# A change to a kernel

A Trainium2 kernel in raw Bass. Each change is traced through the code before it is run; then its result is given, and at the end why.

## The inputs

From the reference program:

~~~python
D_MODEL = 1024
BATCH = 1
SEQ = 1024
DEPTH = 1
SB_HEADS = 8
SB_HEAD_DIM = D_MODEL // SB_HEADS
SB_WIDTH = SB_HEADS * SB_HEAD_DIM
SB_BLOCK = 128
HG_HEADS = 8
HG_KEY_DIM = 128
HG_VAL_DIM = D_MODEL // HG_HEADS
HG_KEY_WIDTH = HG_HEADS * HG_KEY_DIM
HG_VAL_WIDTH = HG_HEADS * HG_VAL_DIM
HG_CHUNK = 64
N_BRANCHES = 2
RMS_EPS = 1e-6
IN_WIDTHS = (SB_WIDTH, SB_WIDTH, SB_WIDTH, SB_WIDTH,
             HG_KEY_WIDTH, HG_KEY_WIDTH, HG_VAL_WIDTH, HG_VAL_WIDTH,
             N_BRANCHES * D_MODEL)
IN_WIDTH = sum(IN_WIDTHS)
kernel_name = "hybrid_stickbreak_hgrn2_gated"
_drawn_inputs = setup_inputs
def setup_inputs(seed: int = 0) -> dict:
    key = jax.random.key(seed)
    ks = jax.random.split(key, 11)
    f32 = jnp.float32
    x = jax.random.normal(ks[0], (BATCH, SEQ, D_MODEL), f32)
    norm_g = 1.0 + 0.02 * jax.random.normal(ks[1], (DEPTH, D_MODEL), f32)
    w_in = jax.random.normal(ks[2], (DEPTH, D_MODEL, IN_WIDTH), f32) * D_MODEL ** -0.5
    b_gate = 0.1 * jax.random.normal(ks[3], (DEPTH, N_BRANCHES * D_MODEL), f32)
    lb_logits = 0.5 * jax.random.normal(ks[4], (DEPTH + 1, HG_HEADS, HG_KEY_DIM), f32)
    hg_norm_g = 1.0 + 0.02 * jax.random.normal(ks[5], (DEPTH, HG_HEADS, HG_VAL_DIM), f32)
    w_sb_proj = jax.random.normal(ks[6], (DEPTH, SB_WIDTH, D_MODEL), f32) * SB_WIDTH ** -0.5
    w_hg_proj = jax.random.normal(ks[7], (DEPTH, HG_VAL_WIDTH, D_MODEL), f32) * HG_VAL_WIDTH ** -0.5
    w_out = jax.random.normal(ks[8], (DEPTH, D_MODEL, D_MODEL), f32) * D_MODEL ** -0.5
    final_norm_g = 1.0 + 0.02 * jax.random.normal(ks[9], (D_MODEL,), f32)
    return {"x": x, "norm_g": norm_g, "w_in": w_in, "b_gate": b_gate, "lb_logits": lb_logits,
            "hg_norm_g": hg_norm_g, "w_sb_proj": w_sb_proj, "w_hg_proj": w_hg_proj,
            "w_out": w_out, "final_norm_g": final_norm_g}
def setup_inputs(seed=0):
    import zlib
    import numpy as np
    out = dict(_drawn_inputs(seed))
    spreads = {}
    factors = {'norm_g': 4.786,
     'b_gate': 4.224,
     'lb_logits': 3.246,
     'hg_norm_g': 8.0,
     'final_norm_g': 2.849}
    for name, (base, spread) in spreads.items():
        noise = np.random.default_rng([zlib.crc32(name.encode()), seed]).standard_normal(out[name].shape)
        drawn = base * np.exp(spread * noise) if base else spread * noise
        out[name] = __import__('jax').numpy.asarray(drawn.astype(out[name].dtype))
    for name, factor in factors.items():
        out[name] = (out[name] * factor).astype(out[name].dtype)
    return out
~~~

## The kernel

This version passes the check below. Parts that the changes do not touch are left out, as marked.

~~~python
from contextlib import ExitStack
import concourse.bass as bass
from concourse import mybir
F32 = mybir.dt.float32
F32R = mybir.dt.float32r
I32 = mybir.dt.int32
ACT = mybir.ActivationFunctionType
ALU = mybir.AluOpType
P = 128
D = 1024
S = 1024
KT = D // P
NT = S // P
HEADS = 8
HALF = S // 2
QUAD = KT // 2
EPS = 1e-6
BELOW_ALL = -1e30
SB_SCALE = float(P) ** -0.5
LEVELS = 7
TAKEN = LEVELS + 4
# ... lines 22 to 26 left out
SB_Q, SB_K, SB_V, SB_Z, HG_Q, HG_F, HG_I, HG_Z, GATES = range(9)
P1, P6, P7, P5, P2, P3, P4 = range(7)
PRODUCTS = 7
# ... lines 30 to 32 left out
SPLIT_ORDER = (P1, P7, P6, P5, P2, P3, P4)
# ... lines 34 to 36 left out
HEAD_PAIRS = ((SB_Q, SB_K), (SB_V, SB_Z), (HG_Q, HG_F), (HG_I, HG_Z))
QK_PAIR, VZ_PAIR, QF_PAIR, IZ_PAIR, GATE_PAIR = range(5)
N_HEAD_PAIRS = HEADS * len(HEAD_PAIRS)
N_GATE_PANELS = 2 * D // P
N_GATE_PAIRS = N_GATE_PANELS // 2
N_PAIRS = N_HEAD_PAIRS + N_GATE_PAIRS
POINTS = 4 * PRODUCTS
PAIR_POINTS = 2 * PRODUCTS
QK_AT = {0: 0, 2: 1, 4: 2, 6: 3, 8: 4, 11: 5, 14: 6, 17: 7}
TURN_AT = {3: (0, 0), 5: (1, 0), 7: (2, 0), 9: (3, 0), 12: (4, 0), 13: (4, 1), 15: (5, 0), 16: (5, 1),
           18: (6, 0), 19: (6, 1), 21: (7, 0), 22: (7, 1)}
# ... lines 48 to 56 stand in the diff
LAST_HG_PANEL = HG_PANEL0 + KT - 1 + 2
NORM_PIECES = [(i, slice(0, D)) for i in range(NT - 1)] + [(NT - 1, slice(0, HALF)), (NT - 1, slice(HALF, D))]
# ... lines 59 to 66 left out
def need(engine, semaphore, value):
    if isinstance(value, int) and value <= 0:
        return
    engine.wait_ge(semaphore, value)
# ... lines 71 to 74 left out
def build(nc, x, norm_g, w_in, b_gate, lb_logits, hg_norm_g, w_sb, w_hg, w_out, final_g, out):
    ctx = ExitStack()
    with ctx:
        def sem(name):
            return ctx.enter_context(nc.semaphore(name))
        KB = 1024
        BLOCK = 4 * KB
        BASE = (nc.sbuf_base + 31) // 32 * 32
        def place(name, offset, free, dt=F32):
            return nc.alloc_sbuf_tensor_at(name, [P] + list(free), dt, offset=BASE + offset)
# ... lines 85 to 88 left out
        raw_a11 = place("raw_a11", P7 * OPERAND + 8 * KB, [QUAD, HALF])
        raw_a22 = place("raw_a22", P6 * OPERAND + 8 * KB, [QUAD, HALF])
        raw_a12 = place("raw_a12", P3 * OPERAND + 8 * KB, [QUAD, HALF])
# ... lines 92 to 97 stand in the diff
        t2 = place("t2", W + 36 * KB, [QUAD, P])
        w_hi = place("w_hi", W + 8 * KB, [4, KT, P], F32R)
        w_lo = place("w_lo", W + 24 * KB, [4, KT, P], F32R)
        REST = W + 38 * KB
        def block_at(i):
            return REST + i * BLOCK + (32 if i > 12 else 0) + (32 if i > 14 else 0)
# ... lines 104 to 110 stand in the diff
        k_raw = place("k_raw", block_at(4), [S])
# ... lines 112 to 120 left out
        i_tok = place("i_tok", block_at(10), [NT, P])
# ... lines 122 to 131 left out
        turn_in = place("turn_in", block_at(15), [S])
        scT = place("scT", block_at(16), [S])
        qk_lo = place("qk_lo", block_at(16), [S], F32R)
        at = block_at(17)
        ident = place("ident", at, [P])
# ... lines 137 to 154 left out
        def own_tile(e, part):
            return block_at(5 + 2 * e + part) if e < 6 else (2 * (e - 6) + part) * BLOCK
        def tiles(name, of, dt=F32):
# ... lines 158 to 164 stand in the diff
        OHG = OPERAND
        ohg_hi = tiles("ohg_hi", lambda e: OHG + 2 * e * BLOCK, F32R)
        ohg_lo = tiles("ohg_lo", lambda e: OHG + (2 * e + 1) * BLOCK, F32R)
# ... lines 168 to 180 left out
        z_d = nc.dram_tensor("z_d", (HEADS, P, S), F32, kind="Internal").ap()
        hz_d = nc.dram_tensor("hz_d", (HEADS, P, S), F32, kind="Internal").ap()
        gate_d = nc.dram_tensor("gate_d", (N_GATE_PANELS, P, S), F32, kind="Internal").ap()
        banks = ctx.enter_context(nc.psum_tensor("banks", [P, 8, HALF], F32))
        pj = [banks[:, 0, :], banks[:, 1, :]]
        hb = banks[:, 4:6, :].rearrange("p a n -> p (a n)")
        turned = banks[:, 6, :]
        attended = banks[:, 7, :]
# ... lines 189 to 203 left out
        s_hi_ready = sem("s_hi_ready")
# ... lines 205 to 210 stand in the diff
        product_done = sem("product_done")
        block_taken = sem("block_taken")
        first_taken = sem("first_taken")
        p1_copied = sem("p1_copied")
        c12_step = sem("c12_step")
        k_hi_ready = sem("k_hi_ready")
# ... lines 217 to 224 stand in the diff
        hq_sig = sem("hq_sig")
        hq_ready = sem("hq_ready")
        tok_done = sem("tok_done")
        tok_ready = sem("tok_ready")
        qk_done = sem("qk_done")
# ... lines 230 to 241 left out
        hs_taken = sem("hs_taken")
# ... lines 243 to 251 left out
        sq_hi_ready = sem("sq_hi_ready")
# ... lines 253 to 266 stand in the diff
        ohg_sig_done = sem("ohg_sig_done")
# ... lines 268 to 289 left out
        stored = sem("stored")
# ... lines 291 to 304 stand in the diff
            return (osb_in[e % 2], 32 * (e // 2 + 1)) if e < KT - 2 else (osb_in[e - 4], 32)
        def ohg_loads(e):
            return ohg_in[e % 2], 32 * (e // 2 + 1)
        def xT_bank(g):
            return banks[:, g if g < KT else 2 + (g - KT) % 6, :]
# ... lines 310 to 319 left out
        def _(sp):
# ... lines 321 to 324 left out
            def load_pair(n, columns):
                if isinstance(n, int) and n == 1:
                    sp.wait_ge(w_ready, PRODUCTS)
                need(sp, raw_sum, 4 * n)
                for i in range(2):
                    sp.dma_start(w_raw[:, i, :, :], by_rows(w_in[0])[:, :, bass.ds(columns[i], P)]).then_inc(w_loaded, 16)
# ... lines 331 to 355 stand in the diff
            def store_gate(g, i):
                sp.wait_ge(gate_made[i], g + 1)
# ... lines 358 to 364 stand in the diff
                             by_rows(source)[:, :, bass.ds(first, P)]).then_inc(panel_loaded[t % 2], 16)
# ... lines 366 to 372 left out
            with nc.allow_non_contiguous_dma(reason="gains and biases, one value to a partition"):
                load_small(lb_in[:, 0, :], lb_logits[0].rearrange("h p -> p h"))
                load_small(lb_in[:, 1, :], lb_logits[1].rearrange("h p -> p h"))
                load_small(hgn[:, :], hg_norm_g[0].rearrange("h p -> p h"))
# ... lines 377 to 405 stand in the diff
            for t in range(KT - 1):
                load_panel(HG_PANEL0 + t, w_hg[0], t * P)
            for e, column in enumerate(OUT_COLUMNS):
# ... lines 409 to 422 left out
        def _(pool):
# ... lines 424 to 458 left out
            def tt(dst, a, b, op):
                return nc.gpsimd.tensor_tensor(dst, a, b, op)
            def split(n, order, s, raw):
# ... lines 462 to 477 stand in the diff
            pool.wait_ge(w_loaded, 32)
            split(0, FIRST_SPLIT_ORDER, P1, raw_block(0, 0))
            split(0, FIRST_SPLIT_ORDER, P2, raw_block(1, 0))
# ... lines 481 to 486 left out
            for i, (dst, s) in enumerate(((raw_a11, P1), (raw_a12, P2))):
                pool.wait_ge(a_ready, QUAD * (i + 1))
                tt(flat(dst), flat(a_hi[s]).bitcast(F32), flat(a_lo[s]).bitcast(F32), ALU.add).then_inc(a_back, 1)
# ... lines 490 to 518 stand in the diff
            for t in range(HG_PANEL0 + KT - 1):
                if t < 2:
                    pool.wait_ge(product_done, PRODUCTS * (N_PAIRS - 1) + (P7 if t == 0 else P2) + 1)
# ... lines 522 to 528 left out
        def _(act):
            def copy(dst, src):
                return nc.scalar.activation(dst, src, ACT.Copy)
            act.wait_ge(const_made, IDENT_MADE)
            nc.scalar.activation(square_dump[:, 0:P], ident[:, :], ACT.Sqrt).then_inc(ss_done, 1)
            def norm_tiles(first, n):
                for i in range(first, first + n):
                    act.wait_ge(x_in[i], 16)
                    act.wait_ge(ss_done, i + 1)
                    nc.scalar.activation(square_dump[:, :], x_tok[:, i, :], ACT.Square,
# ... lines 539 to 546 stand in the diff
            def split_first(s):
# ... lines 548 to 560 stand in the diff
            copy(ident_r[:, :], ident[:, :]).then_inc(rounded, 1)
            split_first(P1)
            split_first(P2)
# ... lines 564 to 573 left out
            for k in range(KT):
# ... lines 575 to 578 left out
                if k >= QUAD:
                    nc.scalar.activation(a_hi[P4][:, k % QUAD, :], xT_bank(g), ACT.Copy,
                                         scale=ng[:, k:k + 1]).then_inc(a_hi_ready, 1)
            for s, raw, sums in ((P5, raw_s1, 1), (P7, raw_a11, 2), (P6, raw_a22, 3), (P3, raw_a12, 4)):
                act.wait_ge(a_sum, sums if s != P3 else 4)
                copy(flat(a_hi[s]), flat(raw)).then_inc(s_hi_ready, 1)
            def take_c11(n, dst):
                copy(halfs(dst, 0), pair_bank(n, P1)).then_inc(first_taken, 1)
            def copy_p1(pair, n):
# ... lines 588 to 600 stand in the diff
            def q_split(h):
# ... lines 602 to 611 stand in the diff
                n = min(4, j + 1 - first)
                act.wait_ge(wtr_done, 12 * h + g + 1)
                need(act, pv_done, 8 * h + j)
# ... lines 615 to 622 stand in the diff
                def keys(t):
                    return t[:, S - n:S].rearrange("p (c m) -> p c m", c=n_banks)
                nc.scalar.activation(keys(beta[j % 2]), score, ACT.Sigmoid, scale=SB_SCALE)
                nc.scalar.activation(keys(kappa[j % 2]), score, ACT.Sigmoid, scale=-SB_SCALE).then_inc(sig_done, 1)
# ... lines 627 to 629 left out
            def attend_hg(a, u):
# ... lines 631 to 644 left out
                if u == 11:
                    act.wait_ge(ho_done, a + 1)
                    for b in range(2):
                        nc.scalar.activation(halfs(scT, b), halfs(hb, b), ACT.Square).then_inc(sq_done, 1)
                        nc.scalar.activation(halfs(sq_hi, b), halfs(hb, b), ACT.Square).then_inc(sq_hi_ready, 1)
# ... lines 650 to 656 stand in the diff
                if i == 2:
                    act.wait_ge(wtr_done, TURNS * h + turn_group(6, 1) + 1)
                nc.scalar.activation(hi[:, :], raw[:, :], ACT.Copy, scale=float(P)).then_inc(part_hi, 1)
            def first_half(h, attend):
                a = h - 1
                for u in range(POINTS):
# ... lines 663 to 670 left out
                    if u == PAIR_POINTS + 9:
                        act.wait_ge(product_done, PRODUCTS * n + P2 + 1)
                        need(act, tok_done, 4 * h)
                        take_c11(pair, turn_in)
                    if u == 12:
# ... lines 676 to 689 stand in the diff
                for u in range(POINTS):
# ... lines 691 to 695 left out
                    if u == 9:
                        act.wait_ge(product_done, PRODUCTS * n + P2 + 1)
                        need(act, hg_stored, 16 * h)
                        take_c11(pair, hq)
                    if u == PAIR_POINTS + 9:
# ... lines 701 to 713 stand in the diff
                        nc.scalar.activation(forget[:, :], forget[:, :], ACT.Sigmoid).then_inc(hf_sig, 1)
                        act.wait_ge(hf_sig, h + 1)
                        nc.scalar.activation(forget[:, :], forget[:, :], ACT.Identity, scale=one_m_lb[:, bass.ds(h, 1)],
                                             bias=lb[:, bass.ds(h, 1)]).then_inc(forget_ready, 1)
# ... lines 718 to 737 left out
            def finish_gate(g):
                act.wait_ge(block_taken, 5 * (N_HEAD_PAIRS + g) + 5)
# ... lines 740 to 746 stand in the diff
            def fetch_ohg(e):
                act.dma_start(ohg_raw[e][:, :], ohg_d[e]).then_inc(ohg_loads(e)[0], 16)
                act.dma_start(z_in[e % 2][:, :], hz_d[e]).then_inc(ohg_loads(e)[0], 16)
# ... lines 750 to 752 left out
            def split_panel(t, hi):
                act.wait_ge(panel_loaded[t % 2], 16 * (t // 2) + 16)
                copy(hi, w_raw[:, t % 2, :, :]).then_inc(panel_hi, 1)
            for g in range(N_GATE_PAIRS):
                n = N_HEAD_PAIRS + g
                done = PRODUCTS * n
                final = g == N_GATE_PAIRS - 1
                for p in range(PAIR_POINTS):
# ... lines 761 to 771 stand in the diff
                        act.wait_ge(product_done, done + P2 + 1)
                        if g == 0:
                            act.wait_ge(z_stored, 16 * 2 * HEADS)
                        else:
                            act.wait_ge(gate_stored[0], 16 * g)
                        make_gate(g, 0, slice(0, HALF), pair_bank(n, P1)).then_inc(first_taken, 1)
# ... lines 778 to 802 stand in the diff
            def fetch_gate(t):
# ... lines 804 to 809 stand in the diff
            fetch_gate(0)
# ... lines 811 to 848 left out
        def _(dve):
            v = nc.vector
            def tt(dst, a, b, op):
                return v.tensor_tensor(dst, a, b, op)
# ... lines 853 to 894 left out
            def take_u2(pair, n):
                dve.wait_ge(p1_copied, n + 1)
                take(n, 0, P6 + 1, u2[:, :], pair_bank(pair, P6), u3[:, :])
            def take_u3(pair, n):
                take(n, 1, P7 + 1, u3[:, :], pair_bank(pair, P7), u2[:, :])
# ... lines 900 to 1008 left out
            def take_level(a, u):
                size = 1 << (u - 1)
                dve.wait_ge(hs_done, TAKEN * a + u + 4)
                dve.wait_ge(decayed, 8 * a + u)
                even, odd = grow(u)
                half = halfs(hb, (u + 1) % 2)
                chunks = scT[:, :].rearrange("p (n t) -> p n t", n=NT)
                if size < 32:
                    dve.wait_ge(const_made, CONSTANTS)
                    dve.wait_ge(hs_taken, TAKEN * a + TAKEN_AT.get(u - 1, 6))
                    for first in range(0, P, 32):
                        rows = slice(first, first + 32)
                        last = v.copy_predicated(chunks[rows, :, rows].rearrange("p n (i two b) -> p n i two b", two=2, b=size)[:, :, :, 1, :],
                                                 level_mask[rows, u - 1, first // 2:first // 2 + 16].bitcast(I32).rearrange("p (i b) -> p i b", b=size)
                                                 .unsqueeze(1).broadcast_to([32, NT, 16 // size, size]),
                                                 half[rows, 0:NT * 16].rearrange("p (n i b) -> p n i b", n=NT, b=size))
                    last.then_inc(hs_taken, TAKEN_AT[u] - TAKEN_AT.get(u - 1, 6))
                multiply_totals(a, u, even, odd)
# ... lines 1027 to 1037 left out
            def take_output(a):
                for b in range(2):
                    dve.wait_ge(sq_hi_ready, 2 * a + b + 1)
# ... lines 1041 to 1051 stand in the diff
                a = h - 1
                qk = pairs[0] == QK_PAIR
                parts = [(pair if pair < GATE_PAIR else i) for i, pair in enumerate(pairs)]
# ... lines 1055 to 1062 left out
                if attend:
                    take_level(a, 4)
                    take_level(a, 5)
                take_c12(pairs[0], n)
# ... lines 1067 to 1098 stand in the diff
                weigh(h, 2)
                take_u3(QF_PAIR, n)
# ... lines 1101 to 1145 left out
            with dve.Fori(0, HEADS - 1) as i:
                first_half(i + 1, 4 * i + 4, (QK_PAIR, VZ_PAIR), True)
# ... lines 1148 to 1156 stand in the diff
            def split_ohg(e):
                raw, z = ohg_raw[e][:, :], z_in[e % 2][:, :]
# ... lines 1159 to 1185 left out
            dve.wait_ge(gate_stored[1], 16)
# ... lines 1187 to 1214 stand in the diff
                dve.wait_ge(panel_done, 2 * t + b + 1)
                dve.wait_ge(gate_loaded[b], 16 * t + 16)
                tt(halfs(y_sum[:, t, :], b), pj[b], gate_in[:, b, :], ALU.mult).then_inc(gated, 1)
# ... lines 1218 to 1254 left out
        def _(pe):
# ... lines 1256 to 1288 left out
            def project(parity, n, p):
# ... lines 1290 to 1292 left out
                last = multiply(pair_bank(parity, s), s, range(2 * (p % 2), 2 * (p % 2) + 2), s <= P5)
                if p % 2 == 1:
# ... lines 1295 to 1305 stand in the diff
                    need(pe, on_done, 2 * h)
# ... lines 1307 to 1309 left out
                for c in range(n_banks):
                    for z, (q, k) in enumerate(((q_hi, k_hi), (q_hi, k_lo), (q_lo, k_hi))):
                        last = mm(banks[:, 4 + c, 0:m], tile(q, j), k[:, c * m:(c + 1) * m], start=z == 0, stop=z == 2)
                        if z == 0 and c == n_banks - 1:
                            mm(banks[:, 4 + c, m - P:m], ident_r[:, :], earlier[:, :], start=False, stop=False, skip_group_check=True)
                last.then_inc(qk_done, 1)
# ... lines 1316 to 1321 stand in the diff
                    last = nc.tensor.transpose(tile(turned, i % 4), beta[j % 2][:, S - n + i * P:S - n + (i + 1) * P], ident[:, :])
                last.then_inc(wtr_done, 1)
# ... lines 1324 to 1332 left out
            def attend_hg(a, u):
# ... lines 1334 to 1382 left out
                if u == 11:
                    pe.wait_ge(state_step, 7 * a + 7)
                    for n in range(NT):
                        last = mm(tile(hb, n), i_tok[:, n, :], tile(scT, n), start=True, stop=n == 0)
                        if n:
                            last = mm(tile(hb, n), tile(hk, n - 1), tile(hq, n), start=False, stop=True)
                    last.then_inc(ho_done, 1)
                if u == 12:
                    pe.wait_ge(sq_split, 2 * a + 2)
                    for b, bank in enumerate((turned, attended)):
# ... lines 1393 to 1413 stand in the diff
                for u in range(POINTS):
# ... lines 1415 to 1417 left out
            def second_half(h):
                for u in range(POINTS):
                    pair = u // PAIR_POINTS + 2
# ... lines 1421 to 1428 stand in the diff
                        scores(h, QK_AT[u])
# ... lines 1430 to 1528 left out
~~~

## The check

Each version is built for the chip and then run in the instruction-level simulator with its race detector on. The run must end, and the outputs must be finite and agree with the reference within bounds. A version can fail by a data race, a semaphore race, a deadlock, NaN or inf, wrong values, a read of memory that it has not written, or a refusal by the build. The simulator fills memory that was never written with NaN and refuses most reads of bytes that still belong to an earlier tile.

## Change 1, to the kernel above

~~~diff
--- before.py
+++ after.py
@@ -48,9 +48,10 @@
 PV_AT = {4: 0, 6: 1, 8: 2, 10: 3, 14: 4, 17: 5, 20: 6, 23: 7}
 FINISH_AT = {10: 0, 23: 1}
 HIGH_AT = {19: 0, 22: 1, 25: 2}
-V_AT = {1: 0, 2: 1}
-I_AT = {4: 0, 5: 1}
-HG_AT = {1: 0, 3: 1, 6: 3, 8: 4, 10: 5, 13: 6, 15: 7, 18: 8, 20: 9, 22: 11, 25: 12}
+V_AT, I_AT = 1, 5
+HG_AT = {1: 0, 3: 1, 6: 3, 9: 4, 12: 5, 14: 6, 17: 7, 19: 8, 21: 9, 24: 11, 27: 12}
+OSB_FETCHED = {1: (0,), 2: (1, 2), 3: (3,), 4: (4,), 5: (5,), 7: (6, 7)}
+OSB_GATED = {2: (0,), 3: (1, 2), 4: (3,), 5: (4,), 6: (5,), 7: (6, 7)}
 HG_PANEL0 = KT
 OUT_PANEL0 = 2 * KT
 OUT_COLUMNS = (2, 3, 0, 1, 4, 5, 6, 7)
@@ -92,6 +93,7 @@
         raw_a21 = place("raw_a21", P3 * OPERAND, [QUAD, HALF])
         W = PRODUCTS * OPERAND
         w_raw = place("w_raw", W, [2, KT, P])
+        w_other = place("w_other", W + 38 * KB + 3 * BLOCK, [2, KT, P])
         b_hi = place("b_hi", W + 8 * KB, [PRODUCTS, QUAD, P], F32R)
         b_lo = place("b_lo", W + 22 * KB, [PRODUCTS, QUAD, P], F32R)
         b_sum = place("b_sum", W + 22 * KB, [PRODUCTS, QUAD, P])
@@ -104,7 +106,6 @@
         u2 = place("u2", block_at(0), [HALF])
         u3 = place("u3", block_at(0) + 2 * KB, [HALF])
         z_out = place("z_out", block_at(1), [S])
-        z_sig = place("z_sig", block_at(13), [S])
         v_tok = place("v_tok", block_at(2), [NT, P])
         k_hi = place("k_hi", block_at(3), [S], F32R)
         k_lo = place("k_lo", block_at(4), [S], F32R)
@@ -158,7 +159,7 @@
             return [place(f"{name}{e}", of(e), [S], dt) for e in range(KT)]
         osb_hi = tiles("osb_hi", lambda e: own_tile(e, 0), F32R)
         osb_lo = tiles("osb_lo", lambda e: own_tile(e, 1), F32R)
-        osb_gate = tiles("osb_gate", lambda e: own_tile(e, 0))
+        osb_z = tiles("osb_z", lambda e: own_tile(e, 0))
         osb_raw = tiles("osb_raw", lambda e: own_tile(e, 1))
         y_hi = tiles("y_hi", lambda e: own_tile(e, 0), F32R)
         y_lo = tiles("y_lo", lambda e: own_tile(e, 1), F32R)
@@ -205,6 +206,7 @@
         s_ready = sem("s_ready")
         lb_step = sem("lb_step")
         w_loaded = sem("w_loaded")
+        other_loaded = sem("other_loaded")
         raw_sum = sem("raw_sum")
         hi_ready = sem("hi_ready")
         w_ready = sem("w_ready")
@@ -217,8 +219,6 @@
         q_hi_ready = sem("q_hi_ready")
         qk_split = sem("qk_split")
         z_stored = sem("z_stored")
-        z_sig_done = sem("z_sig_done")
-        z_silu = sem("z_silu")
         hf_sig = sem("hf_sig")
         forget_ready = sem("forget_ready")
         hk_ready = sem("hk_ready")
@@ -253,14 +253,16 @@
         sq_split = sem("sq_split")
         on_done = sem("on_done")
         hn_done = sem("hn_done")
+        log_done = sem("log_done")
         rms_done = sem("rms_done")
-        recip_done = sem("recip_done")
         hg_norm = sem("hg_norm")
         hg_stored = sem("hg_stored")
         gate_made = [sem("gate_made0"), sem("gate_made1")]
         gate_stored = [sem("gate_stored0"), sem("gate_stored1")]
         osb_in = [sem("osb_in0"), sem("osb_in1"), sem("osb_in6"), sem("osb_in7")]
         ohg_in = [sem("ohg_in0"), sem("ohg_in1")]
+        osb_times_z = sem("osb_times_z")
+        osb_sig_done = sem("osb_sig_done")
         osb_gated = sem("osb_gated")
         osb_hi_ready = sem("osb_hi_ready")
         osb_split = sem("osb_split")
@@ -291,14 +293,14 @@
         block = ctx.enter_context(nc.Block())
         def halfs(t, b):
             return t[:, b * HALF:(b + 1) * HALF]
-        def quarter(t, i):
-            return t[:, i * S // 4:(i + 1) * S // 4]
         def flat(t):
             return t[:, :, :].rearrange("p k n -> p (k n)")
         def part_of(b, s):
             return b[:, s, :, :].rearrange("p k e -> p (k e)")
-        def raw_block(rows, panel):
-            return w_raw[:, panel, rows * QUAD:(rows + 1) * QUAD, :].rearrange("p k e -> p (k e)")
+        def raw_block(rows, panel, raw=w_raw):
+            return raw[:, panel, rows * QUAD:(rows + 1) * QUAD, :].rearrange("p k e -> p (k e)")
+        def gate_raw(g):
+            return (w_raw, w_loaded, 32 * (N_HEAD_PAIRS + 1 + g // 2)) if g % 2 == 0 else (w_other, other_loaded, 32 * (g // 2 + 1))
         def by_rows(w):
             return w.rearrange("(k p) e -> p k e", p=P)
         def osb_loads(e):
@@ -331,25 +333,31 @@
             def load_head_pair(h, pair):
                 load_pair(4 * h + pair, [group * D + h * P for group in HEAD_PAIRS[pair]])
             def load_gate_pair(g):
-                load_pair(N_HEAD_PAIRS + g, [GATES * D + (2 * g + i) * P for i in range(2)])
+                if g == 1:
+                    sp.wait_ge(qk_done, 8 * HEADS)
+                elif g == 0:
+                    sp.wait_ge(raw_sum, 4 * N_HEAD_PAIRS)
+                else:
+                    sp.wait_ge(raw_sum, 4 * (N_HEAD_PAIRS + g - 1))
+                raw, loaded, _ = gate_raw(g)
+                for i in range(2):
+                    column = GATES * D + (2 * g + i) * P
+                    sp.dma_start(raw[:, i, :, :], by_rows(w_in[0])[:, :, column:column + P]).then_inc(loaded, 16)
             def store_sb(h):
                 sp.wait_ge(sb_taken, 2 * h + 2)
                 sp.dma_start(osb_d[h], o_sb[:, :]).then_inc(sb_stored, 16)
             def store_hg(h):
                 sp.wait_ge(hg_norm, h + 1)
                 sp.dma_start(ohg_d[h], hq[:, :]).then_inc(hg_stored, 16)
-            def store_z(h):
-                sp.wait_ge(z_silu, h + 1)
-                sp.dma_start(z_d[h], z_out[:, :]).then_inc(z_stored, 16)
-            def store_hz(h):
-                sp.wait_ge(block_taken, 5 * (4 * h + 3) + 4)
-                sp.dma_start(hz_d[h], z_out[:, :]).then_inc(z_stored, 16)
+            def store_z(h, pair, dst):
+                sp.wait_ge(block_taken, 5 * (4 * h + pair) + 4)
+                sp.dma_start(dst[h], z_out[:, :]).then_inc(z_stored, 16)
             def step(h, after):
                 load_head_pair(h, 1)
                 if after:
                     store_sb(h - 1)
                 load_head_pair(h, 2)
-                store_z(h)
+                store_z(h, 1, z_d)
                 load_head_pair(h, 3)
                 if after:
                     store_hg(h - 1)
@@ -358,7 +366,7 @@
                 sp.dma_start(gate_d[2 * g + i], gate_out[i][:, :]).then_inc(gate_stored[i], 16)
             def load_panel(t, source, first):
                 if isinstance(t, int) and t < 2:
-                    sp.wait_ge(raw_sum, 4 * N_PAIRS)
+                    sp.wait_ge(raw_sum, 4 * (N_PAIRS - 1))
                 else:
                     sp.wait_ge(panel_ready, t - 1)
                 sp.dma_start(w_raw[:, t % 2, :, :],
@@ -377,29 +385,30 @@
                 load_small(bg[:, :], b_gate[0].rearrange("(k p) -> p k", p=P))
             step(0, False)
             load_head_pair(1, 0)
-            store_hz(0)
+            store_z(0, 3, hz_d)
             with sp.Fori(0, HEADS - 2) as i:
                 step(i + 1, True)
                 load_head_pair(i + 2, 0)
-                store_hz(i + 1)
+                store_z(i + 1, 3, hz_d)
             step(HEADS - 1, True)
             load_gate_pair(0)
-            store_hz(HEADS - 1)
+            store_z(HEADS - 1, 3, hz_d)
             load_gate_pair(1)
             store_sb(HEADS - 1)
+            load_gate_pair(2)
             store_gate(0, 1)
-            load_gate_pair(2)
+            load_gate_pair(3)
             store_gate(0, 0)
             store_gate(1, 1)
             store_hg(HEADS - 1)
-            for g in range(3, N_GATE_PAIRS):
-                load_gate_pair(g)
-                store_gate(g - 2, 0)
-                store_gate(g - 1, 1)
-            for t in range(2):
-                load_panel(t, w_sb[0], t * P)
-            store_gate(N_GATE_PAIRS - 2, 0)
-            store_gate(N_GATE_PAIRS - 1, 1)
+            for g in range(2, N_GATE_PAIRS):
+                if g + 2 < N_GATE_PAIRS:
+                    load_gate_pair(g + 2)
+                elif g + 2 == N_GATE_PAIRS:
+                    for t in range(2):
+                        load_panel(t, w_sb[0], t * P)
+                store_gate(g - 1, 0)
+                store_gate(g, 1)
             store_gate(N_GATE_PAIRS - 1, 0)
             for t in range(2, KT):
                 load_panel(t, w_sb[0], t * P)
@@ -462,16 +471,16 @@
                 place_in = order.index(s) + 1
                 pool.wait_ge(hi_ready, PRODUCTS * n + place_in)
                 tt(part_of(b_lo, s), raw, part_of(b_hi, s).bitcast(F32), ALU.subtract).then_inc(w_ready, 1)
-            def sum_t7(n):
-                tt(part_of(b_sum, P7), raw_block(1, 1), raw_block(0, 1), ALU.subtract).then_inc(raw_sum, 1)
-            def sum_t5(n):
-                tt(part_of(b_sum, P5), raw_block(0, 1), raw_block(0, 0), ALU.subtract).then_inc(raw_sum, 1)
-            def sum_t6(n):
+            def sum_t7(n, raw=w_raw):
+                tt(part_of(b_sum, P7), raw_block(1, 1, raw), raw_block(0, 1, raw), ALU.subtract).then_inc(raw_sum, 1)
+            def sum_t5(n, raw=w_raw):
+                tt(part_of(b_sum, P5), raw_block(0, 1, raw), raw_block(0, 0, raw), ALU.subtract).then_inc(raw_sum, 1)
+            def sum_t6(n, raw=w_raw):
                 pool.wait_ge(raw_sum, 4 * n + RAW_T5)
-                tt(t2[:, :, :].rearrange("p k e -> p (k e)"), raw_block(1, 1), part_of(b_sum, P5), ALU.subtract).then_inc(raw_sum, 1)
-            def sum_t4(n):
+                tt(t2[:, :, :].rearrange("p k e -> p (k e)"), raw_block(1, 1, raw), part_of(b_sum, P5), ALU.subtract).then_inc(raw_sum, 1)
+            def sum_t4(n, raw=w_raw):
                 pool.wait_ge(raw_sum, 4 * n + RAW_T6)
-                tt(part_of(b_sum, P4), raw_block(1, 0), t2[:, :, :].rearrange("p k e -> p (k e)"), ALU.subtract).then_inc(raw_sum, 1)
+                tt(part_of(b_sum, P4), raw_block(1, 0, raw), t2[:, :, :].rearrange("p k e -> p (k e)"), ALU.subtract).then_inc(raw_sum, 1)
             def freed(n, s):
                 pool.wait_ge(product_done, products_before(n - 1, s))
             t2_flat = t2[:, :, :].rearrange("p k e -> p (k e)")
@@ -490,29 +499,31 @@
             split(0, FIRST_SPLIT_ORDER, P7, part_of(b_sum, P7))
             split(0, FIRST_SPLIT_ORDER, P6, t2_flat)
             split(0, FIRST_SPLIT_ORDER, P3, raw_block(1, 1))
-            def prepare(n):
-                pool.wait_ge(w_loaded, 32 * n + 32)
+            def prepare(n, raw=w_raw, loaded=w_loaded, count=None):
+                pool.wait_ge(loaded, 32 * n + 32 if count is None else count)
                 freed(n, P1)
-                split(n, SPLIT_ORDER, P1, raw_block(0, 0))
+                split(n, SPLIT_ORDER, P1, raw_block(0, 0, raw))
                 freed(n, P7)
-                sum_t7(n)
+                sum_t7(n, raw)
                 split(n, SPLIT_ORDER, P7, part_of(b_sum, P7))
                 freed(n, P5)
-                sum_t5(n)
-                sum_t6(n)
+                sum_t5(n, raw)
+                sum_t6(n, raw)
                 freed(n, P6)
                 split(n, SPLIT_ORDER, P6, t2_flat)
                 split(n, SPLIT_ORDER, P5, part_of(b_sum, P5))
                 freed(n, P2)
-                split(n, SPLIT_ORDER, P2, raw_block(1, 0))
+                split(n, SPLIT_ORDER, P2, raw_block(1, 0, raw))
                 freed(n, P3)
-                split(n, SPLIT_ORDER, P3, raw_block(1, 1))
+                split(n, SPLIT_ORDER, P3, raw_block(1, 1, raw))
                 freed(n, P4)
-                sum_t4(n)
+                sum_t4(n, raw)
                 split(n, SPLIT_ORDER, P4, part_of(b_sum, P4))
             prepare(1)
-            with pool.Fori(0, N_PAIRS - 2) as i:
+            with pool.Fori(0, N_HEAD_PAIRS - 2) as i:
                 prepare(i + 2)
+            for g in range(N_GATE_PAIRS):
+                prepare(N_HEAD_PAIRS + g, *gate_raw(g))
             def split_panel(t, hi, lo):
                 pool.wait_ge(panel_hi, t + 1)
                 nc.gpsimd.tensor_tensor(lo, w_raw[:, t % 2, :, :], hi.bitcast(F32), ALU.subtract).then_inc(panel_ready, 1)
@@ -539,8 +550,8 @@
                                          accum_out=rstd[:, i:i + 1]).then_inc(ss_done, 1)
                     act.wait_ge(ss_done, i + 2)
                     nc.scalar.activation(rstd[:, i:i + 1], rstd[:, i:i + 1], ACT.Sqrt, scale=1.0 / D, bias=EPS).then_inc(rms_x, 1)
-            def raw_operand(s):
-                return {P1: raw_block(0, 0), P2: raw_block(1, 0), P3: raw_block(1, 1), P4: part_of(b_sum, P4),
+            def raw_operand(s, raw=w_raw):
+                return {P1: raw_block(0, 0, raw), P2: raw_block(1, 0, raw), P3: raw_block(1, 1, raw), P4: part_of(b_sum, P4),
                         P5: part_of(b_sum, P5), P6: t2[:, :, :].rearrange("p k e -> p (k e)"), P7: part_of(b_sum, P7)}[s]
             def made_by(s):
                 return {P4: RAW_T4, P5: RAW_T5, P6: RAW_T6, P7: RAW_T7}.get(s, 0)
@@ -548,13 +559,13 @@
                 act.wait_ge(w_loaded, 32)
                 need(act, raw_sum, made_by(s))
                 copy(part_of(b_hi, s), raw_operand(s)).then_inc(hi_ready, 1)
-            def split(n, s):
+            def split(n, s, raw=w_raw, loaded=w_loaded, count=None):
                 if made_by(s):
                     act.wait_ge(raw_sum, 4 * n + made_by(s))
                 else:
-                    act.wait_ge(w_loaded, 32 * n + 32)
+                    act.wait_ge(loaded, 32 * n + 32 if count is None else count)
                 act.wait_ge(product_done, products_before(n - 1, s))
-                copy(part_of(b_hi, s), raw_operand(s)).then_inc(hi_ready, 1)
+                copy(part_of(b_hi, s), raw_operand(s, raw)).then_inc(hi_ready, 1)
             norm_tiles(0, 4)
             act.wait_ge(const_made, EARLIER_MADE)
             copy(earlier[:, :], earlier_raw[:, :]).then_inc(rounded, 1)
@@ -588,13 +599,13 @@
                 act.wait_ge(product_done, PRODUCTS * n + 1)
                 act.wait_ge(block_taken, 5 * n - 2)
                 copy(u3[:, :], pair_bank(pair, P1)).then_inc(p1_copied, 1)
-            def pair_point(pair, n, p, last=False):
+            def pair_point(pair, n, p, next_raw=(), last=False):
                 if p == 1:
                     split(n, P4)
                     copy_p1(pair, n)
                 following = {6: P1, 7: P7, 9: P6, 10: P5, 11: P2, 12: P3}
                 if p in following and not last:
-                    split(n + 1, following[p])
+                    split(n + 1, following[p], *next_raw)
             def k_split(h):
                 act.wait_ge(block_taken, 5 * (4 * h) + 4)
                 copy(k_hi[:, :], k_raw[:, :]).then_inc(k_hi_ready, 1)
@@ -602,10 +613,10 @@
                 act.wait_ge(block_taken, 5 * (4 * h) + 5)
                 act.wait_ge(first_taken, 4 * h + 1)
                 copy(q_hi[:, :], q_raw[:, :]).then_inc(q_hi_ready, 1)
-            def tokens(h, dst, done):
-                for g in range(2):
-                    act.wait_ge(tok_done, done + g)
-                    yield copy(dst[:, 4 * g:4 * g + 4, :].rearrange("p t e -> p (t e)"), attended).then_inc(tok_ready, 1)
+            def take_tokens(dst, done):
+                for g, bank in enumerate((attended, turned)):
+                    act.wait_ge(tok_done, done + (g + 1))
+                    copy(dst[:, 4 * g:4 * g + 4, :].rearrange("p t e -> p (t e)"), bank).then_inc(tok_ready, 1)
             def take_turned(h, j, part):
                 g = turn_group(j, part)
                 first = 4 * part
@@ -615,8 +626,6 @@
                 copy(wT[:, first:first + n, :].rearrange("p t e -> p (t e)"), turned[:, 0:n * P]).then_inc(wT_ready, 1)
             def sigmoids(h, j):
                 n = (j + 1) * P
-                if j == 1:
-                    act.wait_ge(z_silu, h + 1)
                 act.wait_ge(qk_done, 8 * h + j + 1)
                 n_banks, m = score_banks(j)
                 score = banks[:, 4:4 + n_banks, 0:m]
@@ -650,7 +659,9 @@
                 if u == 12:
                     act.wait_ge(hn_done, a + 1)
                     for b in range(2):
-                        nc.scalar.activation(halfs(scT, b), (turned, attended)[b], ACT.Sqrt, bias=EPS).then_inc(rms_done, 1)
+                        nc.scalar.activation(halfs(scT, b), (turned, attended)[b], ACT.Ln, bias=EPS).then_inc(log_done, 1)
+                    act.wait_ge(log_done, 2 * a + 2)
+                    nc.scalar.activation(scT[:, :], scT[:, :], ACT.Exp, scale=-0.5).then_inc(rms_done, 1)
             def high_part(h, i):
                 hi, raw, made = ((qk_hi, scT, 1), (pair_hi, pair_raw, 2), (quad_hi, quad_raw, 4))[i]
                 act.wait_ge(product_made, 4 * h + made)
@@ -676,14 +687,9 @@
                         k_split(h)
                     if u == 14:
                         q_split(h)
-                    if u == POINTS - 1:
-                        act.wait_ge(block_taken, 5 * n + 4)
-                        nc.scalar.activation(z_sig[:, :], z_out[:, :], ACT.Sigmoid).then_inc(z_sig_done, 1)
                     if attend:
-                        if u in I_AT:
-                            g = I_AT[u]
-                            act.wait_ge(tok_done, 4 * a + 3 + g)
-                            copy(i_tok[:, 4 * g:4 * g + 4, :].rearrange("p t e -> p (t e)"), attended).then_inc(tok_ready, 1)
+                        if u == I_AT:
+                            take_tokens(i_tok, 4 * a + 2)
                         if u in HG_AT:
                             attend_hg(a, HG_AT[u])
             def second_half(h):
@@ -701,13 +707,12 @@
                         act.wait_ge(product_done, PRODUCTS * n + P2 + 1)
                         act.wait_ge(pv_done, 8 * h + 8)
                         take_c11(pair, turn_in)
-                    if u in V_AT:
-                        g = V_AT[u]
-                        act.wait_ge(tok_done, 4 * h + 1 + g)
-                        copy(v_tok[:, 4 * g:4 * g + 4, :].rearrange("p t e -> p (t e)"), attended).then_inc(tok_ready, 1)
+                    if u == V_AT:
+                        take_tokens(v_tok, 4 * h)
+                        sigmoids(h, 0)
                     if u in TURN_AT and TURN_AT[u][1] == 1:
                         take_turned(h, *TURN_AT[u])
-                    if u in QK_AT:
+                    if QK_AT.get(u, 0) > 0:
                         sigmoids(h, QK_AT[u])
                     if u == 13:
                         act.wait_ge(block_taken, 5 * (4 * h + 2) + 4)
@@ -740,7 +745,10 @@
                 make_gate(g, 0, slice(HALF, S), gate_out[0][:, HALF:S]).then_inc(gate_made[0], 1)
             def fetch_osb(e):
                 act.dma_start(osb_raw[e][:, :], osb_d[e]).then_inc(osb_loads(e)[0], 16)
-                act.dma_start(osb_gate[e][:, :], z_d[e]).then_inc(osb_loads(e)[0], 16)
+                act.dma_start(osb_z[e][:, :], z_d[e]).then_inc(osb_loads(e)[0], 16)
+            def osb_sigmoid(e):
+                act.wait_ge(osb_times_z, e + 1)
+                nc.scalar.activation(osb_z[e][:, :], osb_z[e][:, :], ACT.Sigmoid).then_inc(osb_sig_done, 1)
             def osb_high(e):
                 act.wait_ge(osb_gated, e + 1)
                 copy(osb_hi[e][:, :], osb_raw[e][:, :]).then_inc(osb_hi_ready, 1)
@@ -761,11 +769,9 @@
                     u = p + PAIR_POINTS * g
                     if p == 0 and g > 0:
                         finish_gate(g - 1)
-                    pair_point(n, n, p, final)
-                    if g < 2 and u in I_AT:
-                        i = I_AT[u]
-                        act.wait_ge(tok_done, 4 * (HEADS - 1) + 3 + i)
-                        copy(i_tok[:, 4 * i:4 * i + 4, :].rearrange("p t e -> p (t e)"), attended).then_inc(tok_ready, 1)
+                    pair_point(n, n, p, () if final else gate_raw(g + 1), final)
+                    if u == I_AT:
+                        take_tokens(i_tok, 4 * (HEADS - 1) + 2)
                     if g < 2 and u in HG_AT:
                         attend_hg(HEADS - 1, HG_AT[u])
                     if p == 9:
@@ -778,25 +784,23 @@
                     if p == 12:
                         act.wait_ge(block_taken, 5 * n + 4)
                         make_gate(g, 1, slice(0, S), gate_out[1][:, :]).then_inc(gate_made[1], 1)
-                    if 1 <= g <= KT - 2 and p == 3:
+                    if p == 3:
                         if g == 1:
                             act.wait_ge(sb_stored, 16 * HEADS)
                             act.wait_ge(z_stored, 16 * 2 * HEADS)
                         if g == 2:
                             act.wait_ge(hg_stored, 16 * HEADS)
-                        fetch_osb(g - 1)
-                    if g >= 2 and p == 9:
-                        osb_high(g - 2)
-                    if final:
-                        if p == 3:
+                        if final:
                             act.wait_ge(product_done, done + P1 + 1)
-                            fetch_osb(KT - 2)
-                            fetch_osb(KT - 1)
-                        if p == 11:
-                            osb_high(KT - 2)
-                            split_panel(0, w_hi[:, 0, :, :])
-                        if p == 12:
-                            osb_high(KT - 1)
+                        for e in OSB_FETCHED.get(g, ()):
+                            fetch_osb(e)
+                    for order, e in enumerate(OSB_GATED.get(g, ())):
+                        if p == (7, 9)[order]:
+                            osb_sigmoid(e)
+                        if p == (11, 12)[order]:
+                            osb_high(e)
+                    if final and p == 8:
+                        split_panel(0, w_hi[:, 0, :, :])
             finish_gate(N_GATE_PAIRS - 1)
             for i in range(2):
                 act.wait_ge(gate_stored[i], 16 * N_GATE_PAIRS)
@@ -804,6 +808,8 @@
                 for b in range(2):
                     if t > 0:
                         act.wait_ge(gated, 2 * (t - 1) + b + 1)
+                    else:
+                        act.wait_ge(raw_sum, 4 * N_PAIRS)
                     act.dma_start(gate_in[:, b, :], halfs(gate_d[t], b)).then_inc(gate_loaded[b], 16)
             act.wait_ge(product_done, PRODUCTS * N_PAIRS)
             fetch_ohg(0)
@@ -1041,11 +1047,8 @@
                     tt(halfs(sq_lo, b), halfs(scT, b), halfs(sq_hi, b).bitcast(F32), ALU.subtract).then_inc(sq_split, 1)
                 for b in range(2):
                     v.tensor_scalar(halfs(hq, b), halfs(hb, b), hgn[:, bass.ds(a, 1)], None, ALU.mult).then_inc(on_done, 1)
-            def invert(a, i):
-                dve.wait_ge(rms_done, 2 * a + i // 2 + 1)
-                v.reciprocal(quarter(scT, i), quarter(scT, i)).then_inc(recip_done, 1)
             def normalize(a):
-                dve.wait_ge(recip_done, 4 * a + 4)
+                dve.wait_ge(rms_done, a + 1)
                 dve.wait_ge(on_done, 2 * a + 2)
                 tt(hq[:, :], hq[:, :], scT[:, :], ALU.mult).then_inc(hg_norm, 1)
             def first_half(h, n, pairs, attend):
@@ -1067,32 +1070,25 @@
                 if attend:
                     take_level(a, 6)
                 take_c21(pairs[0], n, h)
+                if attend:
+                    take_level(a, 7)
+                take_u2(parts[1], n + 1)
                 if qk:
                     k_low(h)
-                if attend:
-                    take_level(a, 7)
+                take_u3(parts[1], n + 1)
                 if qk:
                     q_low(h)
-                take_u2(parts[1], n + 1)
-                take_u3(parts[1], n + 1)
                 if attend:
                     carry_states(a)
                 take_c22(pairs[1], n + 1, h)
                 if attend:
                     take_output(a)
                 take_c12(pairs[1], n + 1)
-                if attend:
-                    for i in range(3):
-                        invert(a, i)
                 take_c21(pairs[1], n + 1, h)
-                if attend:
-                    invert(a, 3)
             def second_half(h, attended_before):
                 n = 4 * h + 2
                 if attended_before:
                     normalize(h - 1)
-                dve.wait_ge(z_sig_done, h + 1)
-                tt(z_out[:, :], z_out[:, :], z_sig[:, :], ALU.mult).then_inc(z_silu, 1)
                 weigh(h, 0)
                 weigh(h, 1)
                 take_u2(QF_PAIR, n)
@@ -1148,9 +1144,12 @@
                 second_half(i + 1, True)
             dve.wait_ge(pv_done, 8 * HEADS)
             dve.wait_ge(z_stored, 32 * HEADS)
-            def gate_osb(e):
+            def osb_multiply(e):
                 dve.wait_ge(*osb_loads(e))
-                tt(osb_raw[e][:, :], osb_raw[e][:, :], osb_gate[e][:, :], ALU.mult).then_inc(osb_gated, 1)
+                tt(osb_raw[e][:, :], osb_raw[e][:, :], osb_z[e][:, :], ALU.mult).then_inc(osb_times_z, 1)
+            def osb_gate(e):
+                dve.wait_ge(osb_sig_done, e + 1)
+                tt(osb_raw[e][:, :], osb_raw[e][:, :], osb_z[e][:, :], ALU.mult).then_inc(osb_gated, 1)
             def osb_low(e):
                 dve.wait_ge(osb_hi_ready, e + 1)
                 tt(osb_lo[e][:, :], osb_raw[e][:, :], osb_hi[e][:, :].bitcast(F32), ALU.subtract).then_inc(osb_split, 1)
@@ -1187,28 +1186,24 @@
             take_c22(GATE_PAIR, n)
             take_output(a)
             take_c12(GATE_PAIR, n)
-            for i in range(3):
-                invert(a, i)
             dve.wait_ge(gate_stored[0], 16)
             take_c21(GATE_PAIR, n)
-            invert(a, 3)
             normalize(a)
             for g in range(2, N_GATE_PAIRS):
                 n += 1
+                here = OSB_GATED[g]
                 take_u2(n, n)
+                osb_multiply(here[0])
                 take_u3(n, n)
-                gate_osb(g - 2)
+                for e in here[1:]:
+                    osb_multiply(e)
                 dve.wait_ge(gate_stored[1], 16 * g)
                 take_c22(GATE_PAIR, n)
-                if g == N_GATE_PAIRS - 1:
-                    gate_osb(KT - 2)
-                    gate_osb(KT - 1)
-                osb_low(g - 2)
-                if g == N_GATE_PAIRS - 1:
-                    osb_low(KT - 2)
+                for e in here:
+                    osb_gate(e)
                 take_c12(GATE_PAIR, n)
-                if g == N_GATE_PAIRS - 1:
-                    osb_low(KT - 1)
+                for e in here:
+                    osb_low(e)
                 dve.wait_ge(gate_stored[0], 16 * g)
                 take_c21(GATE_PAIR, n)
             def gate_sb(t, b):
@@ -1295,11 +1290,11 @@
                     last.then_inc(product_done, 1)
             def tile(t, n):
                 return t[:, n * P:(n + 1) * P]
-            def turn_tokens(half, before_it):
-                need(pe, tok_ready, before_it)
-                for i in range(4):
-                    last = nc.tensor.transpose(tile(attended, i), tile(turn_in, 4 * half + i), ident[:, :])
-                last.then_inc(tok_done, 1)
+            def turn_tokens():
+                for bank, first in ((attended, 0), (turned, 4)):
+                    for i in range(4):
+                        last = nc.tensor.transpose(tile(bank, i), tile(turn_in, first + i), ident[:, :])
+                    last.then_inc(tok_done, 1)
             def scores(h, j):
                 if j == 0:
                     pe.wait_ge(qk_split, 2 * h + 2)
@@ -1316,6 +1311,8 @@
             def turn(h, j, part):
                 g = turn_group(j, part)
                 pe.wait_ge(w_done, 8 * h + j + 1)
+                if j == 0:
+                    pe.wait_ge(tok_ready, 4 * h + 2)
                 need(pe, wT_ready, TURNS * h + g)
                 n = (j + 1) * P
                 for i in range(4 * part, min(4 * part + 4, j + 1)):
@@ -1393,21 +1390,19 @@
                         mm(bank, mean_w[:, :], halfs(sq_hi, b), start=True, stop=False)
                         last = mm(bank, mean_w[:, :], halfs(sq_lo, b), start=False, stop=True)
                     last.then_inc(hn_done, 1)
-            def turn_inputs(a, g):
-                if g == 0:
-                    pe.wait_ge(block_taken, 5 * (4 * a + 3) + 5)
-                    pe.wait_ge(first_taken, 4 * a + 4)
-                    pe.wait_ge(hs_taken, TAKEN * a + 2)
-                turn_tokens(g, 4 * a + 2 + g)
-            def turn_values(h, g):
-                if g == 0:
-                    pe.wait_ge(block_taken, 5 * (4 * h + 1) + 5)
-                    pe.wait_ge(first_taken, 4 * h + 2)
-                    need(pe, rms_done, 2 * h)
-                turn_tokens(g, 4 * h + g)
+            def turn_inputs(a):
+                pe.wait_ge(block_taken, 5 * (4 * a + 3) + 5)
+                pe.wait_ge(first_taken, 4 * a + 4)
+                pe.wait_ge(hs_taken, TAKEN * a + 4)
+                turn_tokens()
+            def turn_values(h):
+                pe.wait_ge(block_taken, 5 * (4 * h + 1) + 5)
+                pe.wait_ge(first_taken, 4 * h + 2)
+                need(pe, log_done, 2 * h)
+                turn_tokens()
             def hg_pieces(a, u):
-                if u in I_AT:
-                    turn_inputs(a, I_AT[u])
+                if u == I_AT:
+                    turn_inputs(a)
                 if u in HG_AT:
                     attend_hg(a, HG_AT[u])
             def first_half(h):
@@ -1421,8 +1416,8 @@
                     if u in TURN_AT and TURN_AT[u][1] == 0 and TURN_AT[u][0] >= 4:
                         turn(h, *TURN_AT[u])
                     project(pair, 4 * h + pair, u % PAIR_POINTS)
-                    if u in V_AT:
-                        turn_values(h, V_AT[u])
+                    if u == V_AT:
+                        turn_values(h)
                     if u in TURN_AT and not (TURN_AT[u][1] == 0 and TURN_AT[u][0] >= 4):
                         turn(h, *TURN_AT[u])
                     if u in QK_AT:
~~~

### Trace

1. Hunks in order.
- `V_AT, I_AT`, `HG_AT`, `OSB_FETCHED`, `OSB_GATED`: new point tables.
- `w_other`: [2,KT,P], 8 KB at block 3.
- `z_sig` removed; `osb_gate` tiles become `osb_z`.
- Semaphores `other_loaded`, `log_done`, `osb_times_z`, `osb_sig_done` added; `z_sig_done`, `z_silu`, `recip_done` removed.
- `raw_block` takes a buffer; `gate_raw` picks buffer, semaphore and count.
- SP: gate loads, `store_z`, panel loads and their order.
- Pool and Act: splits from either buffer.
- Act: `take_tokens`, Ln/Exp norm, sigmoid of j=0 moved, `osb_sigmoid`, new fetch points, `split_panel(0)` at p 8, `fetch_gate(0)` wait.
- DVE: `invert` removed, `osb_multiply`/`osb_gate` split, `k_low`/`q_low` moved.
- PE: token turns in two banks, new waits.

2. `w_other` covers blocks 3 and 4, where `k_hi`, `k_lo` and `k_raw` live. Can the first load overwrite a live key? `load_gate_pair(1)` has `sp.wait_ge(qk_done, 8 * HEADS)`, which is 64, the last scores of head 7. Those matmuls are the last readers of the split keys, and the split had read `k_raw` before them. This closes.

3. Loading counts. N_HEAD_PAIRS is 32 and N_PAIRS is 40. g=0 waits for `w_loaded` 32*33, the 33rd pair in that buffer. g=2 waits for 32*34, g=6 for 32*36. g=1 waits for `other_loaded` 32, g=7 for 128. Reuse: g=2 loads after `raw_sum` 4*33, the T4 of n=32, last in Pool's `prepare`; g=7 after 4*38, the T4 of n=37 (g=5, also `w_other`). Panels wait for 156, the T4 of n=38, the last user of `w_raw`. Pool's loop ends at n=31 and the unrolled part covers 32 to 39. The counts agree.

4. Does SP's order deadlock? `load_gate_pair(3)` waits for 136, the T4 of n=33; it needs splits that Act does in g=0 and product P4 of n=32. `store_gate(0, 0)`, needed by Act at g=1 p 9, follows it. For a middle trip, g=4: `load_gate_pair(6)` needs the T4 of n=36, split during g=3, then `store_gate(3, 0)` and `store_gate(4, 1)`. Trip g=6 loads both panels after 156, before Act's p 8 of g=7. No cycle appears.

5. `split_panel(0, w_hi[:, 0, :, :])` now runs at p 8 of the final pair, before the p 9 wait for P2. It writes W+8 KB to W+12 KB, which is `b_hi` slots 0 and 1, P1 and P6. Is P6 finished? At p 7 Act runs `osb_sigmoid(6)`, which waits `osb_times_z` 7. DVE posts that after `take_u2(n, n)`, called with threshold `P6 + 1`. So product P6 is done before p 8, through DVE.

6. Norm. `log_done` rises twice per head and Exp waits `2 * a + 2`; `rms_done` rises once and `normalize` waits `a + 1`. `turn_values` waits `log_done` 2h before it overwrites `turned` and `attended`, both read by then. `take_tokens` waits 4h+1, 4h+2 for values and 4a+3, 4a+4 for inputs, matching two increments per `turn_tokens`. `turn` for j=0 waits `tok_ready` 4h+2 before it writes `turned`. The definition behind `hs_taken` +4 is left out.

7. Gating chain in one trip, g=3, tiles 1 and 2. DVE: `take_u2`, multiply 1, `take_u3`, multiply 2, `take_c22`, gates 1 and 2, `take_c12`, lows. Act: sigmoid 1 at p 7, sigmoid 2 at p 9, high 1 at p 11, high 2 at p 12 after `make_gate`, whose `block_taken` 5n+4 comes from DVE work before the lows. No cycle. In-place use of `osb_z` and then `osb_hi` is ordered by `osb_times_z`, `osb_sig_done` and `osb_gated`.

8. Fetch points against the load semaphores. `osb_loads` is unchanged: `(osb_in[e % 2], 32 * (e // 2 + 1)) if e < KT - 2`. Tile 0 counts on `osb_in[0]` to 32; tile 2 counts on the same `osb_in[0]` to 64. `OSB_FETCHED` issues tile 0 at g=1 p 3 and tiles 1 and 2 at g=2 p 3. DVE's wait for tile 0, `dve.wait_ge(*osb_loads(e))` in `osb_multiply(0)`, stands in its g=2 trip after `take_u2`.

9. Does anything hold tile 2's DMAs until that wait has passed? Between g=1 p 3 and g=2 p 3, Act waits on weight loads, Pool's raw sums, products, blocks, gate stores, the hg chain and `hg_stored` 128. The last follows `normalize(a)`, which DVE issues before its g=2 loop, hence before `osb_multiply(0)`. The first Act wait that proves tile 0 landed is `osb_times_z` 1 in `osb_sigmoid(0)`, at p 7 of g=2, after tile 2's issue at p 3. The old schedule issued tile 2 in g=3, behind `osb_high(0)`.

10. So up to four DMAs of 16 can be open on `osb_in[0]`, and the wait for 32 can be met by, say, one DMA of tile 0 and one of tile 2. Does the issuing queue save it? The Trainium skill's DMA page says completion is not FIFO per issuing engine, and that two DMAs in flight sharing one semaphore can let the lower threshold pass early; it asks for one semaphore per in-flight slot.

11. The same occurs for tiles 1 and 3 on `osb_in[1]`: tile 3 is issued at g=3 p 3, and `osb_multiply(1)` waits for 32 in DVE's g=3, with Act's proof only at p 7. Tiles 2 and 4 are clear: `osb_high(2)` at g=3 p 12 precedes tile 4 at g=4. Tiles 3 and 5 are likewise clear, and 6 and 7 own `osb_in6` and `osb_in7`.

12. Weighing. Buffers, counts, panel overwrite and gating chain are ordered by the printed lines. The missing order is on `osb_in[0]`: tile 2's increments are unordered with the wait for tile 0's 32, on every schedule; `osb_in[1]` repeats it. An early pass could also read unlanded data, but the semaphore itself is the first fault. The expected failure is a semaphore race at the tile 0 load wait.

Verdict before the run: it fails with a semaphore race (chance of passing: 9 in 100).

### Result

The version failed with a semaphore race.

~~~text
SemaphoreRace: Activation (I-1809) increments semaphore 181:osb_in0 from 32 to 48 and is not ordered after DVE (I-3037)'s wait for it >= 32, which can be met by Activation (I-1759) (incremented it to 16), Activation (I-1760) (incremented it to 32) and also by Activation (I-1760) (incremented it to 32) and this update: on hardware the wait may pass after either.
~~~

## Trying a fix

Steps 8 to 11 found this fault. Semaphore 181, `osb_in0`, goes 16, 32 by tile 0's two DMAs; the increment from 32 to 48 is tile 2's, unordered with DVE's wait for 32 in `osb_multiply(0)`. Tiles 1 and 3 repeat it. Each open tile can be given its own semaphore; the early fetches can stay.

~~~diff
--- before.py
+++ after.py
@@ -305,5 +305,5 @@
             return w.rearrange("(k p) e -> p k e", p=P)
         def osb_loads(e):
-            return (osb_in[e % 2], 32 * (e // 2 + 1)) if e < KT - 2 else (osb_in[e - 4], 32)
+            return osb_in[e % 4], 32 * (e // 4 + 1)
         def ohg_loads(e):
             return ohg_in[e % 2], 32 * (e // 2 + 1)
~~~

Tiles 0 to 3 get separate semaphores at count 32; tiles 4 to 7 reuse them at 64. Act issues tile 4 after `osb_high(0)`, tile 5 after `osb_high(1)`, and tiles 6 and 7 after `osb_high(2)` and `osb_high(3)`, so each reuse follows the wait for 32. Fetches and waits both take their values from `osb_loads`, and no semaphore is added. The risk left is a second fault in the moved fetches or the early panel split that this race hid. Chance of passing: 85 in 100.

The patched version passed the check.

The pass confirms that no race remains on the four load semaphores in the simulator; the patched version was not run on a chip. The patch cures the fault: it adds no wait and keeps each fetch at its new point. Tiles 1 and 3 are separated by the same line, but no run reported that pair alone. The names `osb_in6` and `osb_in7` are now loose, since they serve tiles 2 and 6, and 3 and 7.

## Why change 1 failed

A wait for at least a count of DMA loads still in flight is safe only if an increment that it did not count is ordered after the wait, or after the increments that it counted. The Trainium skill's DMA page gives the hardware side: DMAs in flight on one semaphore can fill an earlier tile's count. Before the change, `osb_high(0)` stood ahead of tile 2's fetch; after it, nothing orders tile 2's increments after DVE's wait or after tile 0's increments. A chip could therefore multiply stale `osb_raw` or `osb_z` bytes (not run).

The trace in hindsight. The forecast before the run was right. Steps 8 to 10 decided it and hold. The counts recomputed here (32 and 64, 32*33, 32 for g=1 and 128 for g=7, 4*33, 4*38, 156) agree with the printed lines. Step 3's "last in Pool's `prepare`" is loose, since the split of P4 follows `sum_t4`, but that split reads `b_sum`, so T4 is still the last read of the raw buffer.

The result settles the doubt for `osb_in[0]`. Step 11's second fault, tile 3 against tile 1 on `osb_in[1]`, was not reported: the message names one race. The patched version removes it by the same line. Step 6 left one definition open, behind `hs_taken` +4; the pass of the patched version speaks for it in the simulator only.

To carry over. When a change issues DMA loads earlier, find for each shared completion semaphore the line that proves to the issuing engine that the earlier wait has passed, or that the increments which it counts have arrived, and check that it stands before the next load on that semaphore. Where there is no such line, a separate semaphore for each load that can be open at once also serves.
